# A change to a kernel

A Trainium2 kernel in Tile. Each change is traced through the code before it is run; then its result is given, and at the end why.

## The inputs

From the reference program:

~~~python
D_MODEL = 1024
BATCH = 1
SEQ = 256
DEPTH = 2
ATT_HEADS = 8
ATT_HEAD_DIM = 64
ATT_WIDTH = ATT_HEADS * ATT_HEAD_DIM
DILATED_PATTERNS = ((128, 1), (512, 4), (2048, 16))
ATT_BLOCK = 128
ROPE_THETA = 500000.0
ROPE_DIM = ATT_HEAD_DIM // 4
MLSTM_HEADS = 4
MLSTM_HEAD_DIM = 128
MLSTM_WIDTH = MLSTM_HEADS * MLSTM_HEAD_DIM
MLSTM_CHUNK = 64
CONV_WIDTH = 4
FORGET_BIAS = 3.0
D_FF = 4 * D_MODEL
NORM_EPS = 1e-6
COL_AQ = 0
COL_AK = COL_AQ + ATT_WIDTH
COL_AV = COL_AK + ATT_WIDTH
COL_MQ = COL_AV + ATT_WIDTH
COL_MK = COL_MQ + MLSTM_WIDTH
COL_MV = COL_MK + MLSTM_WIDTH
COL_MO = COL_MV + MLSTM_WIDTH
COL_MI = COL_MO + MLSTM_WIDTH
COL_MF = COL_MI + MLSTM_HEADS
COL_GA = COL_MF + MLSTM_HEADS
COL_GB = COL_GA + D_MODEL
D_IN = COL_GB + D_MODEL
kernel_name = "hybrid_dilated_attn_mlstm_gated_block"
_drawn_inputs = setup_inputs
def setup_inputs(seed: int = 0) -> dict:
    key = jax.random.key(seed)
    ks = jax.random.split(key, 16)
    nrm = jax.random.normal
    x = nrm(ks[0], (BATCH, SEQ, D_MODEL), jnp.float32)
    offsets = jax.random.randint(ks[1], (BATCH, 1), 0, 1024, dtype=jnp.int32)
    positions = offsets + jnp.arange(SEQ, dtype=jnp.int32)[None, :]
    norm_mix_w = 1.0 + 0.05 * nrm(ks[2], (DEPTH, D_MODEL), jnp.float32)
    w_in = nrm(ks[3], (DEPTH, D_MODEL, D_IN), jnp.float32) * D_MODEL ** -0.5
    b_in = 0.02 * nrm(ks[4], (DEPTH, D_IN), jnp.float32)
    b_in = b_in.at[:, COL_MF:COL_GA].add(FORGET_BIAS)
    conv_w = nrm(ks[5], (DEPTH, CONV_WIDTH, 2 * MLSTM_WIDTH), jnp.float32) * CONV_WIDTH ** -0.5
    conv_b = 0.02 * nrm(ks[6], (DEPTH, 2 * MLSTM_WIDTH), jnp.float32)
    mlstm_norm_w = 1.0 + 0.05 * nrm(ks[7], (DEPTH, MLSTM_WIDTH), jnp.float32)
    w_proj_att = nrm(ks[8], (DEPTH, ATT_WIDTH, D_MODEL), jnp.float32) * ATT_WIDTH ** -0.5
    w_proj_mlstm = nrm(ks[9], (DEPTH, MLSTM_WIDTH, D_MODEL), jnp.float32) * MLSTM_WIDTH ** -0.5
    w_out = nrm(ks[10], (DEPTH, D_MODEL, D_MODEL), jnp.float32) * D_MODEL ** -0.5
    norm_mlp_w = 1.0 + 0.05 * nrm(ks[11], (DEPTH, D_MODEL), jnp.float32)
    w_ff1 = nrm(ks[12], (DEPTH, D_MODEL, D_FF), jnp.float32) * D_MODEL ** -0.5
    w_ff2 = nrm(ks[13], (DEPTH, D_FF, D_MODEL), jnp.float32) * (0.5 * D_FF ** -0.5)
    final_norm_w = 1.0 + 0.05 * nrm(ks[14], (D_MODEL,), jnp.float32)
    return {"x": x, "positions": positions, "norm_mix_w": norm_mix_w, "w_in": w_in,
            "b_in": b_in, "conv_w": conv_w, "conv_b": conv_b, "mlstm_norm_w": mlstm_norm_w,
            "w_proj_att": w_proj_att, "w_proj_mlstm": w_proj_mlstm, "w_out": w_out,
            "norm_mlp_w": norm_mlp_w, "w_ff1": w_ff1, "w_ff2": w_ff2,
            "final_norm_w": final_norm_w}
def setup_inputs(seed=0):
    import zlib
    import numpy as np
    out = dict(_drawn_inputs(seed))
    spreads = {}
    factors = {'conv_b': 4.825, 'mlstm_norm_w': 2.919}
    for name, (base, spread) in spreads.items():
        noise = np.random.default_rng([zlib.crc32(name.encode()), seed]).standard_normal(out[name].shape)
        drawn = base * np.exp(spread * noise) if base else spread * noise
        out[name] = __import__('jax').numpy.asarray(drawn.astype(out[name].dtype))
    for name, factor in factors.items():
        out[name] = (out[name] * factor).astype(out[name].dtype)
    return out
~~~

## The kernel

This version passes the check below. Parts that the changes do not touch are left out, as marked.

~~~python
import math
from collections import deque
from contextlib import ExitStack
import numpy as np
import concourse.bass as bass
import concourse.tile as tile
from concourse import mybir
from concourse._compat import with_exitstack
F32 = mybir.dt.float32
F32R = mybir.dt.float32r
I32 = mybir.dt.int32
AF = mybir.ActivationFunctionType
OP = mybir.AluOpType
P = 128
S, D, DEPTH, D_IN, D_FF = 256, 1024, 2, 5640, 4096
KT = D // P
AQ, AK, AV, MQ, MK, MV, MO, MI, MF, GA, GB = (
# ... lines 18 to 25 stand in the diff
    c[:, C_TRI:C_TRI + P] = i[:, None] <= i[None, :]
    c[:, C_MASK:C_MASK + P] = np.where(i[:, None] <= i[None, :], 0.0, -BIG)
    def log_count(d):
        n = ((d >= 0) & (d <= 128)).astype(int) + ((d >= 0) & (d % 4 == 0)) + ((d >= 0) & (d % 16 == 0))
        return np.where(n > 0, 8.0 * np.log(np.maximum(n, 1)), -BIG)
    diag = log_count(i[:, None] - i[None, :])
# ... lines 32 to 41 stand in the diff
    return math.ldexp(round(m * 2.0 ** n), e - n)
def parts(x, n, count):
    out = []
    for _ in range(count - 1):
# ... lines 46 to 98 stand in the diff
    cst = one.tile([P, C_END], F32, name="cst")
    ident = one.tile([P, P], F32, name="ident")
    x = one.tile([P, 2, D], F32, name="x")
    slot = [[one.tile([P, KT, S], F32R, name=f"slot{i}{j}") for j in "hl"] for i in range(2)]
    zc = one.tile([P, 8, S + 4], F32, name="zc")
    qk_tok = zc.rearrange("p a b -> p (a b)")[:, :2048].rearrange("p (q t c) -> p q t c", q=2, t=2)
    mqk = one.tile([P, 8, S], F32, name="mqk")
    mog = one.tile([P, 2, 520], F32, name="mog")
    mv = one.tile([P, 2, 4, P + 1], F32, name="mv")
# ... lines 108 to 118 stand in the diff
    sin2 = one.tile([P, 2, 2, 8], F32, name="sin2")
    ones = one.tile([P, P], F32, name="ones")
    mu = one.tile([4, 2, S], F32, name="mu")
    mu_r = one.tile([4, 2, S], F32R, name="mu_r")
    sel = one.tile([4, 4 * P], F32R, name="sel")
# ... lines 124 to 129 left out
    ssq4, ms, rstd, r2, mean, wcol0 = cols(4), cols(2), cols(2), cols(2), cols(2), cols(8)
    gate_a, gate_b, gate_c, gate_d, gate_e = (cols(8) for _ in range(5))
    b_t, c_t, c_g, em, dm, gg, sq, fac = (cols(8) for _ in range(8))
    def rows(w, k0, c0, n):
        return w.rearrange("(k p) c -> p k c", p=P)[:, k0:k0 + 2, c0:c0 + n]
    def bcast(v, n):
        return bass.AP(tensor=v.tensor, offset=v.offset, ap=[[0, P], [1, n]])
# ... lines 137 to 166 stand in the diff
            src, n, _ = steps[i]
            if i:
                sync.dma_start(out=raws[i % N_RAW][:, :, :n], in_=src)
            else:
                for j in range(2):
                    sync.dma_start(out=raws[i][:, j, :n], in_=src[:, j])
    def split(i):
        if i < len(steps):
            n = steps[i][1]
            r, h, lo = raws[i % N_RAW][:, :, :n], his[i % N_SPLIT][:, :, :n], los[i % N_SPLIT][:, :, :n]
            for j in range(2) if i == 0 else [slice(0, 2)]:
                act.activation(h[:, j], r[:, j], AF.Copy)
                vec.tensor_tensor(lo[:, j], r[:, j], h[:, j], op=OP.subtract)
    def by_feature(w, c0, xs, pairs, first, last, st, evac):
        xh, xl = xs
# ... lines 182 to 188 stand in the diff
                for i, (b, kt, blk) in enumerate(order):
                    if i == 4:
                        pump()
                    k, c = 2 * kp + kt, (2 * b + blk) * P
                    o = st["b"][b][:, blk * S:(blk + 1) * S]
                    mm(o, hi[:, kt, c:c + P], xh[:, k, :], kp == first and blk == 0 and kt == 0, False)
# ... lines 195 to 200 stand in the diff
        st = {} if st is None else st
        widths = widths or [n]
        for kp in pairs:
            def fn(hi, lo, kp=kp):
                first, last = begin and kp == pairs[0], end and kp == pairs[-1]
                if kp == pairs[0] and before:
# ... lines 207 to 213 stand in the diff
                    ts = slice(t * P, (t + 1) * P)
                    at = 0
                    for w_i, wd in enumerate(widths):
                        o = st["b"][t][w_i][:, :wd]
                        cs = slice(at, at + wd)
                        for kt in range(2):
                            k = 2 * kp + kt
                            mm(o, xh[:, k, ts], lo[:, kt, cs], first and kt == 0, False)
# ... lines 222 to 227 stand in the diff
    def transpose_x(kp, xs, wcol):
        b = bank()
        for j in range(2):
            for t in range(2):
                pe.transpose(b[:, j * S + t * P:j * S + (t + 1) * P], x[:, t, (2 * kp + j) * P:(2 * kp + j + 1) * P],
                             ident)
        for j in range(2):
            k = 2 * kp + j
            act.activation(xs[0][:, k, :], b[:, j * S:(j + 1) * S], AF.Copy, scale=wcol[:, k:k + 1])
            vec.scalar_tensor_tensor(xs[1][:, k, :], b[:, j * S:(j + 1) * S], wcol[:, k:k + 1],
# ... lines 238 to 244 stand in the diff
        vec.tensor_tensor(ms, s4[:, :, 0], s4[:, :, 1], op=OP.add)
        vec.tensor_scalar(ms, ms, 1.0 / D, EPS, op0=OP.mult, op1=OP.add)
    def root():
        gps.tensor_tensor(rstd, ms, half[:, 0:2], op=OP.pow)
# ... lines 249 to 256 left out
    def rope_tables(pos_i):
# ... lines 258 to 286 left out
        gps.tensor_scalar(h, f, TWO_PI, None, op0=OP.mult)
        gps.tensor_tensor(a, h, a, op=OP.add)
# ... lines 289 to 293 left out
        yield
        act.activation(cos2[:, :, 1, :], r, AF.Sin)
        act.activation(sin2[:, :, 1, :], a, AF.Sin)
# ... lines 297 to 305 stand in the diff
        q.dma_start(out=prm[l][0:8], in_=rows128(norm_mix_w[l], 8))
        q.dma_start(out=prm[l][8:16], in_=rows128(norm_mlp_w[l], 8))
        q.dma_start(out=prm[l][16:48], in_=rows128(conv_w[l], 32))
# ... lines 309 to 326 stand in the diff
            gps.tensor_tensor(csum, csum, cw[:, 24:32], op=OP.add)
            gps.tensor_tensor(csum, csum, b_mqk, op=OP.mult)
            gps.tensor_tensor(bcomb, csum, cb, op=OP.add)
# ... lines 330 to 344 stand in the diff
                for j in range(3):
# ... lines 346 to 355 stand in the diff
                                     bias[:, B_MO + 260 * w_i:B_MO + 260 * w_i + 260], op0=OP.mult, op1=OP.add)
            free(bk)
            if t == 1 and w_i == 1:
                later(gates(), True)
        def gates():
# ... lines 361 to 396 left out
            act.activation(mu_r[:, 0, :], mu[:, 0, :], AF.Copy)
            vec.tensor_tensor(mu_r[:, 1, :], mu[:, 0, :], mu_r[:, 0, :], op=OP.subtract)
            for t in range(2):
                pe.transpose(b[:, 400 + 4 * t:404 + 4 * t], mu[:, 0, t * P:(t + 1) * P], ident[0:4, 0:4])
            vec.tensor_tensor(em, b[:, 400:408], b_t, op=OP.add)
# ... lines 402 to 408 stand in the diff
                yield
        def mv_evac(t, w_i, bk):
            vec.scalar_tensor_tensor(mv[:, t, :, 0:P], bk.rearrange("p (h d) -> p h d", h=4), rstd[:, t:t + 1],
                                     bias[:, B_MV:B_MV + 512].rearrange("p (h d) -> p h d", h=4),
# ... lines 413 to 418 left out
        def mlstm(n):
            yield (tag("gates"), *[tag(f"conv{k}") for k in (0, 2, 4, 6)])
            held = {}
            def scores(h):
                s, m = bank(), bank()
                mm(m[:, 0:S], sel[:, h * P:(h + 1) * P], mu_r[:, 0, :], True, False)
# ... lines 425 to 431 stand in the diff
                act.activation(e[:, 0, :], e[:, 0, :], AF.Exp, bias=c_t[:, h:h + 1])
# ... lines 433 to 439 stand in the diff
                held[h] = pt
                yield
            def values(h):
                pt = held.pop(h)
                b = bank()
                mm(b[:, 0:129], pt[:, 0, :], mv[:, 0, h, :], True, True)
                mm(b[:, 129:258], pt[:, 1, :], mv[:, 0, h, :], True, False)
# ... lines 447 to 453 stand in the diff
            for h in (n, n + 2):
# ... lines 455 to 461 stand in the diff
            v = lambda a: a.rearrange("p (t h) -> p t h", t=2)
            den = num[:, :, :, P]
            vec.scalar_tensor_tensor(v(dm), den, -1.0, den, op0=OP.mult, op1=OP.max)
# ... lines 465 to 478 left out
            for hp in range(2):
                b = bank()
                for j in range(2):
                    for t in range(2):
                        pe.transpose(b[:, j * S + t * P:j * S + (t + 1) * P], num[:, t, 2 * hp + j, 0:P], ident)
                act.activation(Y[0][:, 4 + 2 * hp:6 + 2 * hp, :], b.rearrange("p (a t) -> p a t", a=2), AF.Copy)
                vec.tensor_tensor(Y[1][:, 4 + 2 * hp:6 + 2 * hp, :], b.rearrange("p (a t) -> p a t", a=2),
# ... lines 486 to 492 stand in the diff
                vec.scalar_tensor_tensor(z, bk, rstd[:, t:t + 1], bias[:, 512 * q:512 * q + 512],
# ... lines 494 to 501 stand in the diff
                                  op=OP.mult)
                gps.tensor_tensor(m2[:, :, 8:16], zh[:, :, 0:8], sin2[:, t, 1:2, :].to_broadcast([P, 8, 8]),
                                  op=OP.mult)
# ... lines 505 to 512 stand in the diff
                    later(attention(n))
        def attention(n):
            for p in (n, n + 2):
                b = bank()
# ... lines 517 to 528 stand in the diff
                    qT, kT = qkT[hs, 0, :], qkT[hs, 1, :]
                    b = bank()
                    mm(b[:, 0:P], qT[:, 0:P], kT[:, 0:P], True, True)
                    mm(b[:, P:3 * P], qT[:, P:S], kT, True, True)
                    for t, _, c in parts_[:2]:
# ... lines 534 to 536 left out
                for t, j, c in parts_:
                    act.activation(sn[:, j, c], sn[:, j, c], AF.Exp, scale=-1.0, bias=mn[:, j, t:t + 1],
                                   accum_out=mn[:, j, 2 + t:3 + t])
                yield
                vec.reciprocal(mn[:, :, 2:4], mn[:, :, 2:4])
# ... lines 542 to 548 stand in the diff
                        pe.transpose(b[:, i * P:(i + 1) * P], sn[:, j, i * P:(i + 1) * P], ident)
                    act.activation(pt[:, j], b[:, 0:3 * P].rearrange("p (a t) -> p a t", a=3), AF.Copy)
                    free(b)
                yield
                b = bank()
                for st in range(2):
                    for j in range(2):
# ... lines 556 to 573 stand in the diff
                for j in range(2):
                    k = 4 * c + 2 * b + j
                    act.activation(sg[g][:, k, :], z[:, j, :], AF.Tanh, scale=0.5,
                                   bias=hbias[:, 8 * g + k:8 * g + k + 1])
# ... lines 578 to 585 left out
        def pa_evac(c):
            def evac(b, bk):
# ... lines 588 to 591 left out
                gps.tensor_tensor(s, s, sg[1][:, k:k + 2, :], op=OP.add)
                later(split_mixed(k), True)
            return evac
        def split_mixed(k):
            yield
# ... lines 597 to 603 stand in the diff
                vec.scalar_tensor_tensor(xs, bk, 0.5, xs, op0=OP.mult, op1=OP.add)
                free(bk)
                if t == 1:
# ... lines 607 to 617 stand in the diff
                yield
                mean_square()
                if name == "h":
                    vec.reciprocal(r2, ms)
                else:
                    root()
# ... lines 624 to 634 stand in the diff
                av_ = a.rearrange("p (a t) -> p a t", a=2)
# ... lines 636 to 642 stand in the diff
                xs = x[:, t, c * 512:(c + 1) * 512]
                vec.scalar_tensor_tensor(xs, bk, r2[:, t:t + 1], xs, op0=OP.mult, op1=OP.add)
                free(bk)
                if l + 1 < DEPTH:
# ... lines 647 to 651 left out
        def last_norm(c, t):
            fw = sg[0].rearrange("p a b -> p (a b)")[:, 0:D]
# ... lines 654 to 673 stand in the diff
                    need(flag)
                    f(hi, lo)
                return g
            return fn
        def gated(n0, flags):
            for o, fl in flags.items():
                src, n, f = steps[n0 + o]
# ... lines 681 to 694 stand in the diff
        by_token(W, MV, 512, X, (0, 1, 2, 3), mv_evac)
        n1 = len(steps)
        by_token(W, AQ, 512, X, (0, 1, 2, 3), aqk_evac(0))
        gated(n1, {3: "rope"})
        gated(n1, {3: tag("conv2")})
# ... lines 700 to 705 left out
        n1 = len(steps)
        yb = tuple(s[:, 4:8, :] for s in Y)
        ya = tuple(s[:, 0:4, :] for s in Y)
        for c in range(2):
            by_feature(w_proj_mlstm[l], 512 * c, yb, (0, 1), 0, 1, {}, pb_evac(c))
        for c in range(2):
            by_feature(w_proj_att[l], 512 * c, ya, (0, 1), 0, 1, {}, pa_evac(c))
        gated(n1, {0: tag("yb"), 4: tag("ya")})
        n1 = len(steps)
        for c in range(2):
            by_token(w_out[l], 512 * c, 512, X, (0, 1, 2, 3), out_evac(c))
# ... lines 717 to 727 stand in the diff
            for c in range(2):
                by_token(w_ff2[l], 512 * c, 512, hid(f), (0, 1), ff2_evac(c), st=acc[c], begin=f == 0, end=f == 7,
                         k0=4 * f)
# ... lines 731 to 745 left out
    X, Y = slot
    for l in range(DEPTH):
        layer(l, X, Y)
        X, Y = Y, X
    xv = x_in.rearrange("o (t p) d -> p (o t) d", p=P)
    sync.dma_start(out=x[:, :, 0:S], in_=xv[:, :, 0:S])
    act.dma_start(out=ident, in_=eye)
    w0 = one.tile([8, P], F32, name="w0")
    act.dma_start(out=w0, in_=rows128(norm_mix_w[0], 8))
# ... lines 755 to 762 stand in the diff
    gps.memset(half[:, 2:3], -1.0)
    act.activation(mean, half[:, 0:2], AF.Exp)
# ... lines 765 to 770 stand in the diff
    def warm(n):
        b = bank()
# ... lines 773 to 776 left out
    X = slot[0]
    b = bank()
    pe.transpose(b[:, 0:8], w0, ident[0:8, 0:8])
    vec.tensor_copy(wcol0, b[:, 0:8])
# ... lines 781 to 796 stand in the diff
        yield
        mean_square()
# ... lines 799 to 821 stand in the diff
def kernel(**inputs):
    import concourse.bacc as bacc
    from concourse.bass_utils import run_bass_kernel_spmd
    nc = bacc.Bacc("TRN2", target_bir_lowering=False, num_devices=1)
    arrays, args = {}, []
    for name in _INS:
        a = np.ascontiguousarray(inputs[name])
        arrays[f"in_{name}"] = a
        args.append(nc.dram_tensor(f"in_{name}", a.shape, mybir.dt.from_np(a.dtype), kind="ExternalInput").ap())
    arrays["in_eye"] = np.eye(P, dtype=np.float32)
# ... lines 832 to 837 stand in the diff
    r = run_bass_kernel_spmd(nc, [arrays], core_ids=[0])
    return r.results[0]["out_0"]
~~~

## The check

Each version is built for the chip and then run in the instruction-level simulator with its race detector on. The run must end, and the outputs must be finite and agree with the reference within bounds. A version can fail by a data race, a semaphore race, a deadlock, NaN or inf, wrong values, a read of memory that it has not written, or a refusal by the build. The simulator fills memory that was never written with NaN and refuses most reads of bytes that still belong to an earlier tile. Tile gives a tile its slot at its first write; tiles of one tag take their slots in the order in which the code first writes them, while other ready work may be reordered; a deadlock over slots is found when the kernel is built. The race detector takes semaphore waits and drains, with what follows from them, as order. Queue order serves between TensorE's matmuls and transposes, except in the row-tile case below; on another engine it does not order a compute instruction's write after an earlier compute instruction's read, whatever the distance. It also counts as data races, when nothing orders them, two engines on one PSUM bank and 32-partition quadrant, reads included; two matmuls from different row tiles of one tiling mode into one bank and quadrant; and two Pool instructions in which different Q7 cores both read or both write the same 16 partitions, the cores being counted from each operand's start partition. A wait on an engine's compute instruction covers its earlier compute instructions. Most reads of SBUF or PSUM bytes last written under another tensor's name are refused, padding included.

## Change 1, to the kernel above

~~~diff
--- before.py
+++ after.py
@@ -18,8 +18,8 @@
     0, 512, 1024, 1536, 2048, 2560, 3072, 3584, 3588, 3592, 4616)
 EPS = 1e-6
 BIG = 1.0e30
-AHEAD_SPLIT, N_SPLIT, N_RAW, WARM, LATE = 3, 4, 5, (7, 6), 2.5
-C_TRI, C_MASK, C_B8, C_SEL, C_FREQ, C_END = 0, 128, 256, 640, 1152, 1160
+AHEAD_SPLIT, N_SPLIT, N_RAW, WARM, LATE = 4, 5, 4, (7, 6), 5.0
+C_TRI, C_MASK, C_B8, C_FREQ, C_END = 0, 128, 256, 640, 648
 def shape_constants():
     c = np.zeros((P, C_END), np.float32)
     i = np.arange(P)
@@ -32,10 +32,13 @@
     c[:, C_B8:C_B8 + P] = diag
     c[:, C_B8 + P:C_B8 + 2 * P] = log_count(P + i[:, None] - i[None, :])
     c[:, C_B8 + 2 * P:C_B8 + 3 * P] = diag
-    for h in range(4):
-        c[h, C_SEL + h * P:C_SEL + (h + 1) * P] = -1.0
     e = -np.arange(0, 16, 2, dtype=np.float32) / np.float32(16)
     c[:, C_FREQ:C_FREQ + 8] = np.power(500000.0, e.astype(np.float64)).astype(np.float32)
+    return c
+def selector():
+    c = np.zeros((4, 4 * P), np.float32)
+    for h in range(4):
+        c[h, h * P:(h + 1) * P] = -1.0
     return c
 def few_bits(x, n):
     m, e = math.frexp(x)
@@ -46,53 +49,104 @@
         out.append(few_bits(x, n))
         x -= out[-1]
     return out + [float(np.float32(x))]
+class Plan:
+    HOP, NEAR, ARRIVE = 0.18, 0.13, 1.1
+    def __init__(self):
+        self.now = dict.fromkeys(("pe", "act", "vec", "gps", "dma"), 0.0)
+        self.memory = {}
+        self.last = 0.0
+    @staticmethod
+    def span(ap):
+        (step, _), *free = ap.ap
+        lo = ap.offset % step if step else ap.offset
+        return ap.tensor.name, lo, lo + sum((n - 1) * s for s, n in free) + 1
+    def run(self, engine, cost, ins, outs, after=0.0):
+        begin = self.now[engine]
+        touched = []
+        for aps, writes in ((ins, False), (outs, True)):
+            for ap in aps:
+                name, lo, hi = self.span(ap)
+                cells = self.memory.setdefault(name, {})
+                for (a, b), (wrote, by, read) in cells.items():
+                    if a < hi and lo < b:
+                        hop = self.NEAR if by == engine else self.HOP
+                        begin = max(begin, wrote if by == engine == "pe" else wrote + hop, read if writes else 0.0)
+                touched.append((cells, lo, hi, writes))
+        end = begin + cost
+        self.now[engine] = end
+        end += after
+        for cells, lo, hi, writes in touched:
+            wrote, by, read = cells.get((lo, hi), (0.0, engine, 0.0))
+            cells[lo, hi] = (end, engine, 0.0) if writes else (wrote, by, max(read, end))
+        if engine != "dma":
+            self.last = max(self.last, end)
 class Timed:
-    FIXED = {"pe": 0.003, "act": 0.22, "vec": 0.15, "gps": 0.28}
-    EACH = {"act": 0.00083, "vec": 0.00104, "gps": 0.0036}
-    HOP = 0.25
-    def __init__(self, name, engine, clock):
-        self.name, self.engine, self.clock = name, engine, clock
-    def cost(self, op, o, args):
-        n = math.prod(o.shape[1:])
-        if self.name != "pe":
-            if op == "tensor_tensor" and args == "pow":
-                return 0.2 + 0.2 * n
-            return self.FIXED[self.name] + self.EACH[self.name] * n
-        if op == "transpose":
-            return 0.109
-        return (n if args[0].dtype == F32R else 4 * max(n, args[0].shape[1])) / 2400 + 0.003
+    FIXED = {"act": 0.093, "vec": 0.067, "gps": 0.14}
+    EACH = {"act": 0.00083, "vec": 0.00104, "gps": 0.0022}
+    POINTER = {"act": 0.093, "vec": 0.065, "gps": 0.06}
+    def __init__(self, name, engine, plan):
+        self.name, self.engine, self.plan = name, engine, plan
+    def cost(self, op, out, ins, kw):
+        n, name = math.prod(out.shape[1:]), self.name
+        if name == "pe":
+            m = ins[0].shape[1]
+            if op == "transpose":
+                return 0.109
+            return (n if ins[0].dtype == F32R else 4 * max(n, m) * min(1.0, 0.6 * m / 64)) / 2400 + 0.003
+        if kw.get("op") == OP.pow:
+            return 0.2 * (n + 1)
+        pointers = sum(1 for a in ins if math.prod(a.shape[1:]) < n and len(a.shape) == 2)
+        psum = any(a.tensor.name.startswith("bank") for a in ins)
+        each = self.EACH[name]
+        if name == "vec" and op in ("tensor_scalar", "tensor_copy") and not psum:
+            each /= 2
+        if name == "gps" and op == "tensor_scalar":
+            each *= 1.5
+        return (self.FIXED[name] + each * n + self.POINTER[name] * pointers + 0.05 * psum
+                + 0.093 * ("accum_out" in kw))
     def __getattr__(self, op):
         f = getattr(self.engine, op)
-        if op == "dma_start":
-            return f
-        def timed(out, *args, **kw):
-            c, t = self.clock, self.cost(op, out, "pow" if kw.get("op") == OP.pow else args)
-            if c["side"] is None:
-                c[self.name] += t
+        def timed(*args, **kw):
+            out = kw["out"] if "out" in kw else args[0]
+            aps = [a for a in (*args, *(v for k, v in kw.items() if k not in ("out", "accum_out")))
+                   if isinstance(a, bass.AP) and a is not out]
+            if op == "dma_start":
+                there = [out] if out.space != bass.MemoryType.DRAM else []
+                here = [a for a in aps if a.space != bass.MemoryType.DRAM]
+                self.plan.run("dma", math.prod(out.shape) * 4 / 360e3, here, there, Plan.ARRIVE)
             else:
-                hop = self.HOP if c["last"] != self.name else 0.0
-                c[self.name] = c["side"] = max(c[self.name], c["side"] + hop) + t
-                c["last"] = self.name
-            return f(out, *args, **kw)
+                outs = [out] + ([kw["accum_out"]] if "accum_out" in kw else [])
+                self.plan.run(self.name, self.cost(op, out, aps, kw), aps, outs)
+            return f(*args, **kw)
         return timed
 @with_exitstack
 def trunk(ctx: ExitStack, tc: tile.TileContext, x_in, positions, norm_mix_w, w_in, b_in, conv_w, conv_b,
-          mlstm_norm_w, w_proj_att, w_proj_mlstm, w_out, norm_mlp_w, w_ff1, w_ff2, final_norm_w, eye, consts, out):
+          mlstm_norm_w, w_proj_att, w_proj_mlstm, w_out, norm_mlp_w, w_ff1, w_ff2, final_norm_w, eye, consts, selects, out):
     nc = tc.nc
     one = ctx.enter_context(tc.tile_pool(name="one", bufs=1))
     wpool = ctx.enter_context(tc.tile_pool(name="w", bufs=1))
-    two = ctx.enter_context(tc.tile_pool(name="two", bufs=2))
     pp = ctx.enter_context(tc.tile_pool(name="ps", bufs=1, space=bass.MemoryType.PSUM))
     ctx.enter_context(tc.manual_schedule())
-    clock = {"pe": 0.0, "act": 0.0, "vec": 0.0, "gps": 0.0, "side": None, "last": ""}
-    act, vec, gps, pe = (Timed(n, e, clock) for n, e in (
-        ("act", nc.scalar), ("vec", nc.vector), ("gps", nc.gpsimd), ("pe", nc.tensor)))
-    sync = nc.sync
+    plan = Plan()
+    now = plan.now
+    act, vec, gps, pe, sync = (Timed(n, e, plan) for n, e in (
+        ("act", nc.scalar), ("vec", nc.vector), ("gps", nc.gpsimd), ("pe", nc.tensor), ("sync", nc.sync)))
     banks = deque(pp.tile([P, 512], F32, name=f"bank{i}") for i in range(8))
     def bank():
         return banks.popleft()
     def free(b):
         banks.append(b)
+    rings = {}
+    def ring(name, shape, n=2):
+        size = math.prod(shape[1:])
+        if name not in rings:
+            rings[name] = deque(one.tile([P, size], F32, name=f"{name}{i}") for i in range(n))
+        t = rings[name][0]
+        rings[name].rotate(-1)
+        if len(shape) == 2:
+            return t
+        names = "abc"[:len(shape) - 1]
+        return t.rearrange(f"p ({' '.join(names)}) -> p {' '.join(names)}", **dict(zip(names, shape[1:])))
     raws = [wpool.tile([P, 2, 520], F32, name=f"raw{i}") for i in range(N_RAW)]
     his = [wpool.tile([P, 2, 520], F32R, name=f"hi{i}") for i in range(N_SPLIT)]
     los = [wpool.tile([P, 2, 520], F32R, name=f"lo{i}") for i in range(N_SPLIT)]
@@ -108,11 +162,11 @@
     va = one.tile([P, 2, 512], F32, name="va")
     num = one.tile([P, 2, 4, P + 1], F32, name="num")
     sg = [one.tile([P, 8, S], F32, name=f"sg{i}") for i in range(2)]
-    bias = one.tile([P, 2568], F32, name="bias")
+    bias = one.tile([P, 2056], F32, name="bias")
     nw = one.tile([P, 512], F32, name="nw")
     rbc = one.tile([P, S], F32, name="rbc")
     small = one.tile([P, 256], F32, name="small")
-    col = [one.tile([P, 80], F32, name=f"col{l}") for l in range(DEPTH)]
+    col = [one.tile([P, 84], F32, name=f"col{l}") for l in range(DEPTH)]
     bcomb = one.tile([P, 8], F32, name="bcomb")
     hbias = one.tile([P, 16], F32, name="hbias")
     cos2 = one.tile([P, 2, 2, 8], F32, name="cos2")
@@ -137,30 +191,39 @@
     def mm(o, l, r, start, stop):
         pe.matmul(o, l, r, start=start, stop=stop, skip_group_check=True)
     tasks = []
-    done = set()
+    done = {}
     def later(gen, first=False):
-        task = [clock["pe"], gen, ()]
+        task = [max(now["pe"], plan.last + Plan.HOP), gen, (), first]
         tasks.insert(0, task) if first else tasks.append(task)
+    def mark(flag):
+        done[flag] = plan.last + Plan.HOP
     def pump(force=False):
         for task in list(tasks):
-            late = max(clock["vec"], clock["act"]) - clock["pe"]
-            if not force and (task[0] > clock["pe"] or late > LATE):
+            late = max(now["vec"], now["act"]) - now["pe"]
+            if len(banks) < 2:
+                break
+            if not force and (task[0] > now["pe"] or (late > LATE and not task[3])):
                 continue
-            if not all(f in done for f in task[2]):
+            if not all(f in done and (force or done[f] <= now["pe"]) for f in task[2]):
                 continue
-            clock["side"], clock["last"] = clock["pe"], "pe"
+            keep, plan.last = plan.last, 0.0
             try:
                 task[2] = next(task[1]) or ()
-                task[0] = clock["side"] + Timed.HOP
+                task[0] = plan.last + Plan.HOP
             except StopIteration:
                 tasks.remove(task)
-            clock["side"] = None
-    def need(flag):
+            plan.last = max(keep, plan.last)
+    def until(there):
         n = 0
-        while flag not in done:
+        while not there():
             pump(True)
             n += 1
-            assert n < 300, flag
+            assert n < 300
+    def need(flag):
+        until(lambda: flag in done)
+    def take(n):
+        until(lambda: len(banks) >= n + 2)
+        return [bank() for _ in range(n)]
     steps = []
     def load(i):
         if i < len(steps):
@@ -182,7 +245,7 @@
         for kp in pairs:
             def fn(hi, lo, kp=kp):
                 if kp == first:
-                    st["b"] = [bank(), bank()]
+                    st["b"] = take(2)
                 order = [(b, kt, blk) for b in range(2) for kt in range(2) for blk in range(2)]
                 if kp == first:
                     order.sort(key=lambda o: o[1])
@@ -195,6 +258,7 @@
                     mm(o, hi[:, kt, c:c + P], xl[:, k, :], False, False)
                     mm(o, lo[:, kt, c:c + P], xh[:, k, :], False, kp == last and kt == 1)
                     if kp == last and kt == 1 and blk == 1:
+                        plan.last = 0.0
                         evac(b, st["b"][b])
             steps.append((rows(w, 2 * kp, c0, 512), 512, fn))
     def by_token(w, c0, n, xs, pairs, evac, st=None, begin=True, end=True, k0=0, widths=None, before=None):
@@ -207,7 +271,7 @@
                     before()
                 xh, xl = xs
                 if first:
-                    st["b"] = [[bank() for _ in widths] for _ in range(2)]
+                    st["b"] = [take(len(widths)) for _ in range(2)]
                 for t in range(2):
                     if t:
                         pump()
@@ -222,6 +286,7 @@
                             mm(o, xl[:, k, ts], hi[:, kt, cs], False, False)
                             mm(o, xh[:, k, ts], hi[:, kt, cs], False, last and kt == 1)
                         if last:
+                            plan.last = 0.0
                             evac(t, w_i, st["b"][t][w_i])
                         at += wd
             steps.append((rows(w, k0 + 2 * kp, c0, n), n, fn))
@@ -238,7 +303,7 @@
                                      xs[0][:, k, :].bitcast(F32), op0=OP.mult, op1=OP.subtract)
         free(b)
     def square_x(c, t):
-        junk = two.tile([P, 512], F32, name="junk", tag="big", bufs=4)
+        junk = ring("big", [P, 512], 4)
         act.activation(junk, x[:, t, c * 512:(c + 1) * 512], AF.Square, accum_out=ssq4[:, 2 * t + c:2 * t + c + 1])
     def mean_square():
         s4 = ssq4.rearrange("p (t c) -> p t c", c=2)
@@ -297,9 +362,11 @@
         yield
         gps.tensor_copy(cos2[:, :, 0, :], cos2[:, :, 1, :])
         gps.tensor_scalar(sin2[:, :, 0, :], sin2[:, :, 1, :], -1.0, None, op0=OP.mult)
-        done.add("rope")
+        mark("rope")
     pos_i = one.tile([P, 2], I32, name="pos_i")
-    prm = [one.tile([80, P], F32, name=f"prm{l}") for l in range(DEPTH)]
+    flat = sg[0].rearrange("p a b -> p (a b)")
+    prm = [flat[0:84, l * P:(l + 1) * P] for l in range(DEPTH)]
+    sel_f = flat[0:4, 2 * P:6 * P]
     def rows128(v, n):
         return bass.AP(tensor=v.tensor, offset=v.offset, ap=[[P, n], [1, P]])
     def load_params(l, q):
@@ -309,18 +376,20 @@
         q.dma_start(out=prm[l][48:56], in_=rows128(conv_b[l], 8))
         q.dma_start(out=prm[l][56:64], in_=rows128(b_in[l, MQ:MV], 8))
         q.dma_start(out=prm[l][64:80], in_=rows128(b_in[l, GA:D_IN], 16))
+        q.dma_start(out=prm[l][80:84], in_=rows128(b_in[l, AV:MQ], 4))
+    B_MV, B_MO = 1024, 1536
     def load_bias(l, q):
-        q.dma_start(out=bias[:, 0:1536], in_=bcast(b_in[l, AQ:MQ], 1536))
-        q.dma_start(out=bias[:, 1536:2568], in_=bcast(b_in[l, MV:GA], 1032))
+        q.dma_start(out=bias[:, B_MV:B_MV + 1032], in_=bcast(b_in[l, MV:GA], 1032))
+        q.dma_start(out=bias[:, 0:1024], in_=bcast(b_in[l, AQ:AV], 1024))
         q.dma_start(out=nw, in_=bcast(mlstm_norm_w[l], 512))
-    B_MV, B_MO = 1536, 2048
     def layer(l, X, Y):
         W = w_in[l]
         cl = col[l]
         w_mix, w_mlp, cw, cb = cl[:, 0:8], cl[:, 8:16], cl[:, 16:48], cl[:, 48:56]
-        b_mqk, b_g = cl[:, 56:64], cl[:, 64:80]
+        b_mqk, b_g, b_av = cl[:, 56:64], cl[:, 64:80], cl[:, 80:84]
         tag = lambda s: (l, s)
         def pads():
+            yield ((l, "columns"),)
             csum = gate_a
             gps.tensor_tensor(csum, cw[:, 0:8], cw[:, 8:16], op=OP.add)
             gps.tensor_tensor(csum, csum, cw[:, 16:24], op=OP.add)
@@ -330,15 +399,17 @@
             gps.tensor_scalar(hbias, b_g, 0.5, None, op0=OP.mult)
             gps.tensor_scalar(nw, nw, 0.5, None, op0=OP.mult)
             gps.tensor_scalar(zc[:, :, 0:3], b_mqk[:, :, None].to_broadcast([P, 8, 3]), -1.0, None, op0=OP.mult)
+            mark(tag("pads"))
         def mqk_evac(base):
             def evac(b, bk):
                 later(conv(base + 2 * b, bk))
             return evac
         def conv(k0, bk):
-            yield ((l - 1, "xr"),)
+            yield ((l - 1, "xr"), tag("pads"))
             vec.tensor_tensor(zc[:, k0:k0 + 2, 3:S + 3], bk.rearrange("p (a t) -> p a t", a=2),
                               rbc[:, None, :].to_broadcast([P, 2, S]), op=OP.mult)
             free(bk)
+            yield
             for k in (k0, k0 + 1):
                 act.activation(mqk[:, k, :], zc[:, k, 3:S + 3], AF.Identity, scale=cw[:, 24 + k:25 + k],
                                bias=bcomb[:, k:k + 1])
@@ -346,10 +417,10 @@
                     vec.scalar_tensor_tensor(mqk[:, k, :], zc[:, k, j:j + S], cw[:, 8 * j + k:8 * j + k + 1],
                                              mqk[:, k, :], op0=OP.mult, op1=OP.add)
                 yield
-            th = two.tile([P, 2, S], F32, name="th", tag="big", bufs=4)
+            th = ring("big", [P, 2, S], 4)
             act.activation(th, mqk[:, k0:k0 + 2, :], AF.Tanh, scale=0.5)
             vec.scalar_tensor_tensor(mqk[:, k0:k0 + 2, :], th, 1.0, mqk[:, k0:k0 + 2, :], op0=OP.add, op1=OP.mult)
-            done.add(tag(f"conv{k0}"))
+            mark(tag(f"conv{k0}"))
         def mog_evac(t, w_i, bk):
             c = slice(260 * w_i, 260 * w_i + 260)
             vec.scalar_tensor_tensor(mog[:, t, c], bk[:, :260], rstd[:, t:t + 1],
@@ -402,7 +473,7 @@
             act.activation(em, em, AF.Exp, scale=-1.0)
             free(b)
             act.activation(mog[:, :, 0:512], mog[:, :, 0:512], AF.Tanh, scale=0.5)
-            done.add(tag("gates"))
+            mark(tag("gates"))
             yield
             for t in range(2):
                 vec.scalar_tensor_tensor(mog[:, t, 0:512], mog[:, t, 0:512], 1.0, nw, op0=OP.add, op1=OP.mult)
@@ -425,7 +496,7 @@
                 mm(m[:, 0:S], sel[:, h * P:(h + 1) * P], mu_r[:, 1, :], False, True)
                 mm(s[:, 0:S], mqk[:, 4 + h, 0:P], mqk[:, h, :], True, True)
                 mm(s[:, S:S + P], mqk[:, 4 + h, P:S], mqk[:, h, P:S], True, True)
-                e = two.tile([P, 3, P], F32, name="e")
+                e = ring("e", [P, 3, P])
                 vec.tensor_tensor(e[:, 0:3:2, :], m[:, 0:S].rearrange("p (a t) -> p a t", a=2),
                                   cst[:, None, C_MASK:C_MASK + P].to_broadcast([P, 2, P]), op=OP.add)
                 act.activation(e[:, 1, :], m[:, P:S], AF.Exp, bias=c_g[:, h:h + 1])
@@ -433,7 +504,7 @@
                 act.activation(e[:, 2, :], e[:, 2, :], AF.Exp, bias=c_t[:, 4 + h:5 + h])
                 free(m)
                 yield
-                pt = two.tile([P, 3, P], F32, name="pt")
+                pt = ring("pt", [P, 3, P])
                 vec.scalar_tensor_tensor(pt, s[:, 0:3 * P].rearrange("p (a t) -> p a t", a=3), scale_b, e,
                                          op0=OP.mult, op1=OP.mult)
                 free(s)
@@ -447,7 +518,7 @@
                 mm(b[:, 129:258], pt[:, 2, :], mv[:, 1, h, :], False, True)
                 act.activation(num[:, :, h, :], b[:, 0:258].rearrange("p (t d) -> p t d", t=2), AF.Copy)
                 for t in range(2):
-                    junk = two.tile([P, P], F32, name="junk2")
+                    junk = ring("junk2", [P, P])
                     act.activation(junk, b[:, 129 * t:129 * t + P], AF.Square,
                                    accum_out=sq[:, 4 * t + h:4 * t + h + 1])
                 free(b)
@@ -455,7 +526,7 @@
                 yield from scores(h)
                 values(h)
                 yield
-            done.add(tag(f"heads{n}"))
+            mark(tag(f"heads{n}"))
             if n == 0:
                 return
             yield (tag("heads0"),)
@@ -486,7 +557,7 @@
                                   Y[0][:, 4 + 2 * hp:6 + 2 * hp, :], op=OP.subtract)
                 free(b)
                 yield
-            done.add(tag("yb"))
+            mark(tag("yb"))
         def aqk_evac(q):
             def evac(t, w_i, bk):
                 z = qk_tok[:, q, t, :]
@@ -494,8 +565,8 @@
                                          op0=OP.mult, op1=OP.add)
                 free(bk)
                 zh = z.rearrange("p (h d) -> p h d", h=8)
-                m1 = two.tile([P, 8, 16], F32, name="m1")
-                m2 = two.tile([P, 8, 16], F32, name="m2")
+                m1 = ring("m1", [P, 8, 16])
+                m2 = ring("m2", [P, 8, 16])
                 c16 = cos2[:, t, :, :].rearrange("p a b -> p (a b)")[:, None, :].to_broadcast([P, 8, 16])
                 gps.tensor_tensor(m1, zh[:, :, 0:16], c16, op=OP.mult)
                 gps.tensor_tensor(m2[:, :, 0:8], zh[:, :, 8:16], sin2[:, t, 0:1, :].to_broadcast([P, 8, 8]),
@@ -505,8 +576,7 @@
                 gps.tensor_tensor(zh[:, :, 0:16], m1, m2, op=OP.add)
             return evac
         def av_evac(t, w_i, bk):
-            vec.scalar_tensor_tensor(va[:, t, :], bk, rstd[:, t:t + 1], bias[:, AV:AV + 512],
-                                     op0=OP.mult, op1=OP.add)
+            act.activation(va[:, t, :], bk, AF.Copy, scale=rstd[:, t:t + 1])
             free(bk)
             if t == 1:
                 for n in range(2):
@@ -517,12 +587,12 @@
                 for q in range(2):
                     for t in range(2):
                         pe.transpose(b[:, q * S + t * P:q * S + (t + 1) * P], qk_tok[:, q, t, p * P:(p + 1) * P], ident)
-                qkT = two.tile([P, 2, S], F32, name="qkT")
+                qkT = ring("qkT", [P, 2, S])
                 act.activation(qkT, b.rearrange("p (q t) -> p q t", q=2), AF.Copy)
                 free(b)
                 yield
-                sn = two.tile([P, 2, 3 * P], F32, name="sn")
-                mn = two.tile([P, 2, 4], F32, name="mn")
+                sn = ring("sn", [P, 2, 3 * P])
+                mn = ring("mn", [P, 2, 4])
                 parts_ = [(t, j, slice(P * t, P + 2 * P * t)) for j in range(2) for t in range(2)]
                 for j in range(2):
                     hs = slice(64 * j, 64 * j + 64)
@@ -542,7 +612,7 @@
                 for t, j, c in parts_:
                     vec.tensor_scalar(sn[:, j, c], sn[:, j, c], mn[:, j, 2 + t:3 + t], None, op0=OP.mult)
                 yield
-                pt = two.tile([P, 2, 3, P], F32, name="pta")
+                pt = ring("pta", [P, 2, 3, P])
                 for j in range(2):
                     b = bank()
                     for i in range(3):
@@ -556,18 +626,19 @@
                         c = 64 * (2 * p + j)
                         mm(b[64 * j:64 * j + 64, st * P:S], va[:, st, c:c + 64], pt[:, j, 2 * st:2 + st, :],
                            st == 0, st == 1)
-                act.activation(Y[0][:, p, :], b[:, 0:S], AF.Copy)
-                vec.tensor_tensor(Y[1][:, p, :], b[:, 0:S], Y[0][:, p, :], op=OP.subtract)
+                act.activation(Y[0][:, p, :], b[:, 0:S], AF.Identity, bias=b_av[:, p:p + 1])
+                vec.scalar_tensor_tensor(Y[1][:, p, :], b[:, 0:S], b_av[:, p:p + 1], Y[0][:, p, :].bitcast(F32),
+                                         op0=OP.add, op1=OP.subtract)
                 free(b)
                 yield
-            done.add(tag(f"att{n}"))
+            mark(tag(f"att{n}"))
             if n == 0:
                 return
             yield (tag("att0"),)
-            done.add(tag("ya"))
+            mark(tag("ya"))
         def g_evac(g, c):
             def evac(b, bk):
-                z = two.tile([P, 2, S], F32, name="gz", tag="big", bufs=4)
+                z = ring("big", [P, 2, S], 4)
                 vec.tensor_tensor(z, bk.rearrange("p (a t) -> p a t", a=2),
                                   rbc[:, None, :].to_broadcast([P, 2, S]), op=OP.mult)
                 free(bk)
@@ -597,7 +668,7 @@
             s = sg[0][:, k:k + 2, :]
             act.activation(X[0][:, k:k + 2, :], s, AF.Copy)
             vec.tensor_tensor(X[1][:, k:k + 2, :], s, X[0][:, k:k + 2, :], op=OP.subtract)
-            done.add(tag(f"mix{k}"))
+            mark(tag(f"mix{k}"))
         def out_evac(c):
             def evac(t, w_i, bk):
                 xs = x[:, t, c * 512:(c + 1) * 512]
@@ -607,11 +678,10 @@
                     later(next_x(c, Y, w_mlp, "h"), True)
             return evac
         def next_x(c, xs, wcol, name):
-            yield
             for kp in (2 * c, 2 * c + 1):
                 transpose_x(kp, xs, wcol)
-                yield
-            done.add(tag(f"{name}{c}"))
+                mark(tag(f"{name}{kp}"))
+                yield
             for t in range(2):
                 square_x(c, t)
             if c == 1:
@@ -624,11 +694,11 @@
                 yield
                 if name == "x":
                     broadcast_r()
-                done.add(tag(f"{name}r"))
+                mark(tag(f"{name}r"))
         hid = lambda f: tuple(s[:, 4 * (f % 2):4 * (f % 2) + 4, :] for s in X)
         def ff_evac(f):
             def evac(b, bk):
-                a = two.tile([P, 512], F32, name="fa", tag="big", bufs=4)
+                a = ring("big", [P, 512], 4)
                 act.activation(a, bk, AF.Relu)
                 free(bk)
                 act.activation(a, a, AF.Square)
@@ -636,7 +706,7 @@
                 hh, hl = (s[:, 2 * b:2 * b + 2, :] for s in hid(f))
                 vec.tensor_copy(hh, av_)
                 vec.tensor_tensor(hl, av_, hh, op=OP.subtract)
-                done.add(tag(f"f{f}{b}"))
+                mark(tag(f"f{f}{b}"))
             return evac
         def ff2_evac(c):
             def evac(t, w_i, bk):
@@ -654,20 +724,24 @@
             xw = sg[1].rearrange("p a b -> p (a b)").rearrange("p (t d) -> p t d", t=2)
             ov = out.rearrange("o (t p) d -> p (o t) d", p=P)
             cs = slice(c * 512, c * 512 + 512)
+            m = mean[:, t:t + 1]
             square_x(c, t)
-            vec.tensor_tensor(xw[:, t, cs], x[:, t, cs], fw[:, cs], op=OP.mult)
-            m = mean[:, t:t + 1]
+            if t == 1 and c == 1:
+                vec.tensor_scalar(xw[:, 0], xw[:, 0], rstd[:, 0:1], None, op0=OP.mult)
+                sync.dma_start(out=ov[:, 0], in_=xw[:, 0])
+            else:
+                vec.tensor_tensor(xw[:, t, cs], x[:, t, cs], fw[:, cs], op=OP.mult)
             if c == 0:
                 vec.tensor_scalar(m, ssq4[:, 2 * t:2 * t + 1], 1.0 / D, EPS, op0=OP.mult, op1=OP.add)
                 return
             vec.scalar_tensor_tensor(m, ssq4[:, 2 * t + 1:2 * t + 2], 1.0 / D, m, op0=OP.mult, op1=OP.add)
             gps.tensor_tensor(rstd[:, t:t + 1], m, half[:, 0:1], op=OP.pow)
             if t == 1:
-                for u in range(2):
-                    act.activation(xw[:, u, 0:512], xw[:, u, 0:512], AF.Copy, scale=rstd[:, u:u + 1])
-                    sync.dma_start(out=ov[:, u, 0:512], in_=xw[:, u, 0:512])
-                    vec.tensor_scalar(xw[:, u, 512:D], xw[:, u, 512:D], rstd[:, u:u + 1], None, op0=OP.mult)
-                    act.dma_start(out=ov[:, u, 512:D], in_=xw[:, u, 512:D])
+                vec.tensor_tensor(xw[:, 1, cs], x[:, 1, cs], fw[:, cs], op=OP.mult)
+                act.activation(xw[:, 1, 0:512], xw[:, 1, 0:512], AF.Copy, scale=rstd[:, 1:2])
+                sync.dma_start(out=ov[:, 1, 0:512], in_=xw[:, 1, 0:512])
+                vec.tensor_scalar(xw[:, 1, cs], xw[:, 1, cs], rstd[:, 1:2], None, op0=OP.mult)
+                act.dma_start(out=ov[:, 1, cs], in_=xw[:, 1, cs])
         def when(flag):
             def fn(f):
                 def g(hi, lo):
@@ -681,14 +755,13 @@
                 steps[n0 + o] = (src, n, when(fl)(f))
         n0 = len(steps)
         q, k = {}, {}
-        by_feature(W, MQ, X, (0, 1), 0, 3, q, mqk_evac(0))
-        by_feature(W, MK, X, (0, 1), 0, 3, k, mqk_evac(4))
-        by_feature(W, MQ, X, (2, 3), 0, 3, q, mqk_evac(0))
-        by_feature(W, MK, X, (2, 3), 0, 3, k, mqk_evac(4))
-        gated(n0, {0: (l - 1, "x0"), 4: (l - 1, "x1")})
+        for kp in range(4):
+            by_feature(W, MQ, X, (kp,), 0, 3, q, mqk_evac(0))
+            by_feature(W, MK, X, (kp,), 0, 3, k, mqk_evac(4))
+        gated(n0, {2 * kp: (l - 1, f"x{kp}") for kp in range(4)})
         src, n, f0 = steps[n0 + 5]
         def begin(hi, lo, f0=f0):
-            pads()
+            later(pads(), True)
             f0(hi, lo)
         steps[n0 + 5] = (src, n, begin)
         by_token(W, MO, 520, X, (0, 1, 2, 3), mog_evac, widths=[260, 260])
@@ -717,11 +790,10 @@
         gated(n1, {i: tag(f"mix{2 * i}") for i in range(4)})
         n1 = len(steps)
         f0, f1 = {}, {}
-        by_feature(w_ff1[l], 0, Y, (0, 1), 0, 3, f0, ff_evac(0))
-        by_feature(w_ff1[l], 512, Y, (0, 1), 0, 3, f1, ff_evac(1))
-        by_feature(w_ff1[l], 0, Y, (2, 3), 0, 3, f0, ff_evac(0))
-        by_feature(w_ff1[l], 512, Y, (2, 3), 0, 3, f1, ff_evac(1))
-        gated(n1, {0: tag("h0"), 4: tag("h1")})
+        for kp in range(4):
+            by_feature(w_ff1[l], 0, Y, (kp,), 0, 3, f0, ff_evac(0))
+            by_feature(w_ff1[l], 512, Y, (kp,), 0, 3, f1, ff_evac(1))
+        gated(n1, {2 * kp: tag(f"h{kp}") for kp in range(4)})
         acc = [{}, {}]
         for f in range(8):
             n1 = len(steps)
@@ -755,8 +827,9 @@
     load(0)
     sync.dma_start(out=x[:, :, S:2 * S], in_=xv[:, :, S:2 * S])
     load(1)
+    load(2)
     sync.dma_start(out=x[:, :, 512:D], in_=xv[:, :, 512:D])
-    for i in range(2, N_RAW):
+    for i in range(3, N_RAW):
         load(i)
     vec.memset(ones, 1.0)
     gps.memset(half[:, 0:2], -0.5)
@@ -765,6 +838,7 @@
     load_params(0, gps)
     gps.dma_start(out=pos_i, in_=positions.rearrange("o (t p) -> p (o t)", p=P))
     gps.dma_start(out=cst, in_=consts)
+    gps.dma_start(out=sel_f, in_=selects)
     load_bias(0, gps)
     load_params(1, gps)
     gps.memset(mv[:, :, :, P:P + 1], 1.0)
@@ -781,16 +855,15 @@
     free(b)
     def columns(l):
         b = bank()
-        pe.transpose(b[:, 0:80], prm[l], ident[0:80, 0:80])
-        vec.tensor_copy(col[l], b[:, 0:80])
+        pe.transpose(b[:, 0:84], prm[l], ident[0:84, 0:84])
+        vec.tensor_copy(col[l], b[:, 0:84])
         free(b)
+        mark((l, "columns"))
     def start():
-        transpose_x(1, X, wcol0)
-        yield
-        for kp in (2, 3):
+        for kp in range(1, 4):
             transpose_x(kp, X, wcol0)
-        done.add((-1, "x1"))
-        yield
+            mark((-1, f"x{kp}"))
+            yield
         for t in range(2):
             for c in range(2):
                 square_x(c, t)
@@ -799,23 +872,28 @@
         root()
         columns(0)
         yield
+        yield
         broadcast_r()
-        done.add((-1, "xr"))
+        mark((-1, "xr"))
         yield from rope_tables(pos_i)
-        vec.tensor_copy(sel, cst[0:4, C_SEL:C_SEL + 4 * P])
+        vec.tensor_copy(sel, sel_f)
         columns(1)
     transpose_x(0, X, wcol0)
     warm(WARM[1])
-    done.add((-1, "x0"))
-    later(start())
-    for i in range(AHEAD_SPLIT):
-        split(i)
-        load(i + N_RAW)
+    mark((-1, "x0"))
+    later(start(), True)
+    given = 0
+    def give(n):
+        nonlocal given
+        while given < n:
+            split(given)
+            load(given + N_RAW)
+            given += 1
+    give(2)
     for i, (src, n, fn) in enumerate(steps):
         fn(his[i % N_SPLIT], los[i % N_SPLIT])
         pump()
-        split(i + AHEAD_SPLIT)
-        load(i + AHEAD_SPLIT + N_RAW)
+        give(min(i + AHEAD_SPLIT, 2 * i + 3) + 1)
     assert not tasks
 _INS = ["x", "positions", "norm_mix_w", "w_in", "b_in", "conv_w", "conv_b", "mlstm_norm_w", "w_proj_att",
         "w_proj_mlstm", "w_out", "norm_mlp_w", "w_ff1", "w_ff2", "final_norm_w"]
@@ -832,6 +910,8 @@
     args.append(nc.dram_tensor("in_eye", (P, P), F32, kind="ExternalInput").ap())
     arrays["in_consts"] = shape_constants()
     args.append(nc.dram_tensor("in_consts", (P, C_END), F32, kind="ExternalInput").ap())
+    arrays["in_selects"] = selector()
+    args.append(nc.dram_tensor("in_selects", (4, 4 * P), F32, kind="ExternalInput").ap())
     args.append(nc.dram_tensor("out_0", (1, S, D), F32, kind="ExternalOutput").ap())
     with tile.TileContext(nc) as tc:
         trunk(tc, *args)
~~~

### Trace

1. Diff in order.
 - Constants: `N_SPLIT` 4→5, `N_RAW` 5→4, `AHEAD_SPLIT` 3→4. `C_SEL` leaves `cst` (now 648 columns) and `selector()` makes a (4, 512) input.
 - `Plan`/`Timed`: host-side model; `sync` is wrapped too.
 - Pool `two` gives way to `ring` of fixed tiles in `one`.
 - `bias` 2568→2056, `col` 80→84; `prm` and `sel_f` become views of `sg[0]`.
 - `done` is a dict with `mark`; `pump` stops below two free banks; `take(n)` pumps until n+2 are free.
 - `pads` becomes a task; `conv` waits for it and gains a yield.
 - `av_evac` drops its bias, which attention adds to `Y`.
 - `next_x`/`start` mark each kp; MQ/MK and ff1 interleave by kp.
 - `last_norm` is reordered; `give` paces split and load; `selects` joins the argument list.

2. Split rings. `give(2)` emits splits 0, 1. After step 0, `min(4, 3) + 1` = 4, so splits 2, 3. After step 1, `min(5, 5) + 1` = 6, so splits 4, 5; split 5 lands in `his[0]`, whose step 0 is already emitted. After a middle step i the highest split is i+4, slot (i−1) mod 5, last read by step i−1. Raws: loads 0, 1, 2, then `range(3, N_RAW)` gives 3; `load(given + N_RAW)` refills raw given%4 right after its split. At the end both functions guard with `i < len(steps)`. Every reader precedes its overwriter in emission, which Tile turns into waits.

3. SBUF: raws and splits 13×4160 → 14×4160, +4160; `cst` −2048; `bias` −2048; two `prm` −1024; `col` +64 with each tile padded to 32 bytes. The rings copy the old tag sizes and counts (`big` 4×2048, the others two each). Net −896 bytes, so space shrinks.

4. Does `sg[0]` still hold parameters when gates overwrite it? `prm[0]` has columns 0:128, `prm[1]` 128:256, `sel_f` 256:768: disjoint. Rows 0..83 are filled by 8+8+32+8+8+16+4 = 84, so the transpose with `ident[0:84, 0:84]` reads only written bytes, under the name sg0. The last readers are `vec.tensor_copy(sel, sel_f)` and `columns(1)`. They follow `mark("rope")` with no yield between, so they are emitted in the same `next`. `gated(n1, {3: "rope"})` forces that in AQ's last step. The position of the GA/GB steps is left out; they use `hbias` and `sg`, and the printed AQ steps come directly after MV.

5. `sel` is read by `scores`. Could `scores` come before the copy? `start()` is queued first and exempt from `LATE`; `scores` waits for gates and all convs, and `values`, in the same generator, uses `mv`. Convs already need `(-1, "xr")`, marked just before `rope_tables`. Eight MO/MV steps with several pumps each then lie before `mv` is complete. The order rests on the host clock, not on a flag; the queueing of `mlstm` is left out. A small risk remains.

6. `pads` as a task. It is queued at step n0+5 and yields `(l, "columns")`, marked by `columns(0)` in `start` or `columns(1)`. `conv` yields both flags before touching `zc`, so `zc[:, :, 0:3]`, `bcomb` and the halved `nw` are emitted first. Does `mog_evac` read `rstd` before `root()`? After MQ and MK four convs hold four banks. MO's first `take(2)` leaves 2 free; the second needs 4, so two convs must free theirs, which needs xr and therefore `root()`. The pads are also emitted by then, so gates sees the halved `nw`.

7. Can `if len(banks) < 2: break` starve everything? Main code always leaves two after a take. At MO, 2 are free while `start` takes one and returns it within a stage; the convs only free. With mlstm alive, each generator holds one `s` across a yield, and gates perhaps one. Main holds two for an open by_feature, so at least three remain. In the MLP, acc holds 4 and ff1 takes 2, needing 4 free: 8−4 = 4, exactly enough. Then 2 remain for the transpose of `next_x`, which frees in its stage. By_token at f=0 needs 3 and takes 1 each, from 8 down to 4. No take gets stuck, and the 300 limit is ample.

8. Fixed rings lose pool release, so could `e` be overwritten while still wanted? Normal order is e0 (head 0), e1 (head 1), e0 (head 2), e1 (head 3), each consumed one stage later. A clash would need one generator to advance three stages while the other stands. Matching stages end on the same engine in emission order, so between them the earlier task's time is not the larger one. The `pt`, `qkT`, `sn` and `pta` rings follow the same two-generator pattern. `big` tiles are used up within a single call. WAR on them is tracked as on any tile.

9. Interleaved MQ/MK: `q` and `k` dictionaries keep their banks; `kp == first` starts the bank once, at kp=0, and `last` = 3 closes it. Flags x0..x3 gate steps 0, 2, 4, 6; `next_x` marks kp 0, 1 for c=0 and 2, 3 for c=1, matching x columns 0:512 and 512:1024. ff1 with h0..h3 is the same. The wrapped step n0+5 is MK kp=2, which is ungated.

10. Attention bias. Weights are multiplied by the reciprocal sum before the transpose, so adding b once per output equals adding it to v. Row 64j+d of pair p is feature 128p+64j+d; `col[:, 80 + p]` holds `b_in[AV + 128p + row]`. The match is exact. ScalarE with a [P,1] bias and VectorE with one PSUM tensor input are both legal: the Trainium skill's PSUM page allows VectorE at most one PSUM tensor and does not count pointer scalars. The low half subtracts the rounded `Y[0]` viewed as F32.

11. Bias layout: 0:1024 holds AQ, AK; 1024:2056 holds MV..GA, 1032 wide. `B_MV` 1024 and `B_MO` 1536, +520 = 2056. All slices agree with the tile.

12. `last_norm`: the calls presumably run (c0,t0), (c0,t1), (c1,t0), (c1,t1). The last scales `xw[:, 0]`, whose two halves are written and whose `rstd[0]` was made at (c1,t0). `xw[:, 1, 512:]` is skipped in the branch but written in `if t == 1` before its scaling. All four output quarters are stored.

13. `selects` lies between `consts` and `out` in both signature and args; its DMA is (4, 512) to (4, 512). `nonlocal given` binds in `trunk`. `AP.space` and tiles having `.ap` are host attributes not settled by the printed lines.

14. Weighing: no certain fault was found. The riskiest new access is the read of `sel_f`/`prm[1]` in reused `sg[0]`; it is closed by the copy and `columns(1)` sharing the stage of `mark("rope")`, which AQ needs. The residue is `sel` against early `scores`, which would be a read of unwritten memory. The forecast is a pass.

Verdict before the run: it passes the check (chance of passing: 73 in 100).

### Result

The version passed the check.

## Why change 1 passed

A near version read memory that it had not written, or went out of bounds:

~~~text
RuntimeError: Attempt to read data for sbuf tensor col0_107 (id: 39) accessed memory that's uninitialized
~~~

From that version to this one:

~~~diff
--- before.py
+++ after.py
@@ -390,4 +390,5 @@
         tag = lambda s: (l, s)
         def pads():
+            yield ((l, "columns"),)
             csum = gate_a
             gps.tensor_tensor(csum, cw[:, 0:8], cw[:, 8:16], op=OP.add)
@@ -399,4 +400,5 @@
             gps.tensor_scalar(nw, nw, 0.5, None, op0=OP.mult)
             gps.tensor_scalar(zc[:, :, 0:3], b_mqk[:, :, None].to_broadcast([P, 8, 3]), -1.0, None, op0=OP.mult)
+            mark(tag("pads"))
         def mqk_evac(base):
             def evac(b, bk):
@@ -404,5 +406,5 @@
             return evac
         def conv(k0, bk):
-            yield ((l - 1, "xr"),)
+            yield ((l - 1, "xr"), tag("pads"))
             vec.tensor_tensor(zc[:, k0:k0 + 2, 3:S + 3], bk.rearrange("p (a t) -> p a t", a=2),
                               rbc[:, None, :].to_broadcast([P, 2, S]), op=OP.mult)
@@ -760,5 +762,5 @@
         src, n, f0 = steps[n0 + 5]
         def begin(hi, lo, f0=f0):
-            pads()
+            later(pads(), True)
             f0(hi, lo)
         steps[n0 + 5] = (src, n, begin)
@@ -857,4 +859,5 @@
         vec.tensor_copy(col[l], b[:, 0:84])
         free(b)
+        mark((l, "columns"))
     def start():
         for kp in range(1, 4):
~~~

The easiest place to break is the parameter work in `pads()`. It reads `cw`, `b_mqk`, `cb` and `b_g`, all slices of `col[l]`, which only `vec.tensor_copy(col[l], b[:, 0:84])` in `columns(l)` fills. `columns(0)` is a late stage of `start()`, and `pump` emits such stages by the host clock. Step `n0 + 5` is MK at kp=2. The nearest gate, at step 4, is `x2`, and that flag is marked before `columns(0)`.

The near version called `pads()` directly in `begin`, so its Pool reads could be emitted before the copy. The message names `col0_107` as uninitialized. It does not name the instruction; `tensor_tensor(csum, ...)` is the likely reader.

Here `later(pads(), True)` queues a generator. `yield ((l, "columns"),)` holds it until `mark((l, "columns"))`, which follows the copy. `conv` also waits for `tag("pads")`, so `bcomb` and `zc[:, :, 0:3]` are written before it uses them.

The deciding rule is in the code and the message: a reader must be emitted after its writer, because Tile takes its dependencies from the emitted order. The earlier kernel also called `pads()` directly with no flag. In layer 0, only its clock-driven emission order protected it.

On a chip. No chip run of this version is shown, and a pass in the simulator leaves that open.

The trace in hindsight. Step 6 decided it: it ties `pads` to the `columns` flag and `conv` to both flags, which is the line the near version lacked. One sentence of step 7 is wrong in its count, without effect on the verdict: the transposes of `next_x` never meet `acc` at 4 with ff1 at 2. The gates `h0` to `h3` force the `h` ones out before the ff2 steps take `acc`, while the two open ff1 groups hold at most four banks, so at least four remain and not 2; the `x` ones are queued by `ff2_evac` only after it has freed both banks of `acc[0]`. Step 14 names `sg[0]` as the riskiest access, whereas the near run points to `col0`, which step 6 had already closed.

Step 7 rests on left-out lines for the later ff1 steps, step 12 on the left-out call order of `last_norm`, and step 5 on the left-out queueing of `mlstm`. Step 8 leans on a guess about which generator advances. The pass settles these for the emitted schedule only. Step 13's doubt about host attributes is settled as well, since the build ran.

To carry over. When a change alters the pace of a host-side task queue, check each direct call that reads a tile filled by a queued task, and see whether a flag marked after the filling write gates it.
